# A change to a kernel

A Trainium2 kernel in raw Bass. Each change is traced through the code before it is run; then its result is given, and at the end why.

## The inputs

From the reference program:

~~~python
D_MODEL = 1024
BATCH = 1
SEQ = 512
DEPTH = 1
SB_HEADS = 16
SB_HEAD_DIM = 64
SB_WIDTH = SB_HEADS * SB_HEAD_DIM
RET_HEADS = 4
RET_QK_DIM = 256
RET_V_DIM = 2 * RET_QK_DIM
RET_QK_WIDTH = RET_HEADS * RET_QK_DIM
RET_V_WIDTH = RET_HEADS * RET_V_DIM
N_BRANCH = 2
BLOCK = 128
D_FF = -(-8 * D_MODEL // (3 * 256)) * 256
ROPE_BASE = 10000.0
EPS = 1e-6
N_MOD = 6
IN_SPLITS = (SB_WIDTH, 2 * SB_WIDTH, 3 * SB_WIDTH,
             3 * SB_WIDTH + RET_QK_WIDTH,
             3 * SB_WIDTH + 2 * RET_QK_WIDTH,
             3 * SB_WIDTH + 2 * RET_QK_WIDTH + RET_V_WIDTH,
             3 * SB_WIDTH + 2 * RET_QK_WIDTH + 2 * RET_V_WIDTH)
IN_WIDTH = 3 * SB_WIDTH + 2 * RET_QK_WIDTH + 2 * RET_V_WIDTH + N_BRANCH * D_MODEL
MEM_LEN = 256
MIX_WIDTH = D_MODEL
GDN_HEADS = 4
GDN_HEAD_DIM = 128
GDN_WIDTH = GDN_HEADS * GDN_HEAD_DIM
CFM_WIDTH = MIX_WIDTH - GDN_WIDTH
GDN_SHORT_CONV = 4
CHUNK = 64
CFM_KERNEL = 31
XATTN_HEADS = 4
D_FF_2 = 2816
FFN_CONV = 3
def setup_inputs(seed=0):
    out = dict(first_inputs(seed))
    for name, value in second_inputs(seed + 1).items():
        if name != "x":
            out[name + "_2"] = value
    return out
def setup_inputs(seed=0):
    import zlib
    import numpy as np
    out = dict(_drawn_inputs(seed))
    spreads = {}
    factors = {'g_norm1': 3.233,
     'b_branch': 8.0,
     'g_norm2': 3.221,
     'cfm_ln_b_2': 4.643,
     'ffn_conv_b_2': 3.966,
     'cfm_dw_b_2': 2.728}
    for name, (base, spread) in spreads.items():
        noise = np.random.default_rng([zlib.crc32(name.encode()), seed]).standard_normal(out[name].shape)
        drawn = base * np.exp(spread * noise) if base else spread * noise
        out[name] = jnp.asarray(drawn.astype(out[name].dtype))
    for name, factor in factors.items():
        out[name] = (out[name] * factor).astype(out[name].dtype)
    return out
~~~

## The kernel

This version passes the check below. Parts that the changes do not touch are left out, as marked.

~~~python
from contextlib import ExitStack, contextmanager
import numpy as np
import concourse.bass as bass
from concourse import mybir
F32 = mybir.dt.float32
F32R = mybir.dt.float32r
BF16 = mybir.dt.bfloat16
ALU = mybir.AluOpType
ACT = mybir.ActivationFunctionType
AX = mybir.AxisListType
P = 128
D = 1024
KT = D // P
T = 512
NB = T // P
EPS = 1e-6
UNIT = 1024
RING = 4
AHEAD = RING - 1
# ... lines 20 to 23 left out
RET_VT = 4
D_FF = 2816
FT = D_FF // P
N_MOD = 6
NEG = -1e30
MEM = 256
GDN_H = 4
CONV_G = 4
CONV_C = 31
CONV_F = 3
XH = 4
CFM_T = 4
CFM_SHARED = 9
DVE_TAPS = [(0, j) for j in range(7)] + [(3, j) for j in range(CFM_SHARED)] + [(0, j) for j in range(7, CONV_C)]
# ... lines 38 to 44 stand in the diff
TRI_ORDER = (0, 1, 3, 2)
class At:
# ... lines 47 to 61 left out
    def own(self, ins):
        ins.then_inc(self.sem, 1)
        self.at = self.at + 1
        self.eng.wait_ge(self.sem, self.at.val())
    def next(self, n=1):
        self.at = self.at + n
        self.eng.wait_ge(self.sem, self.at.val())
# ... lines 69 to 81 left out
PHASES = [
    ("sb_v", 8), ("sb_qk", 16), ("sb_out", 16), ("ret", 64), ("merge", 8), ("out", 8),
    ("ff_in", 44), ("ff_out", 24),
# ... lines 85 to 91 stand in the diff
LEVELS = 7
# ... lines 93 to 104 left out
U0, N_UNITS = starts(PHASES)
T0, _ = starts(TILES)
# ... lines 107 to 119 left out
    small = np.concatenate([
        np.ones((P, P)), s == t,
        -(s >= t).astype(f),
        (s < t).astype(f),
        (s <= t).astype(f),
    ], axis=1).astype(f)
# ... lines 126 to 129 left out
def build_program(nc, dram):
    ctx = ExitStack()
    with ctx:
# ... lines 133 to 147 left out
        x_at = at[0]
        x_hi = fixed("x_hi", (P, KT, T), F32R)
        x_lo = fixed("x_lo", (P, KT, T), F32R)
        cols = fixed("cols", (P, N_COLS))
        small = fixed("small", (P, N_SMALL))
# ... lines 153 to 156 left out
        eps = fixed("eps", (P, 2))
        two_sums = fixed("two_sums", (P, KT + 1))
# ... lines 159 to 165 left out
        rcol = fixed("rcol", (P, 32))
        spare = fixed("spare", (P, T))
        rs_sb = spare[:]
        norm_at = at[0]
        sqacc = fixed("sqacc", (P, T))
        sqt = fixed("sqt", (P, T))
        tn = fixed("tn", (P, 2, T))
        over = at[0]
        def overlay(start, *specs):
            out, o = [], start
            for name, shape, dt in specs:
                t, o = put(name, shape, dt, where=o)
                out.append(t)
            assert o <= nc.sbuf_usable_end, (specs, o - nc.sbuf_usable_end)
            return out, o
        gate_t = tn
        (ada0, adac0), _ = overlay(over, ("ada0", (P, 4, UNIT), F32), ("adac0", (P, 2, UNIT), F32))
# ... lines 183 to 199 left out
        (orh, orl, angles, adac, ada1), _ = overlay(
            o2, ("orh", (P, RET_VT, T), F32R), ("orl", (P, RET_VT, T), F32R),
            ("angles", (P, 2 * T), F32), ("adac", (P, UNIT), F32), ("ada1", (P, UNIT), F32))
        cos, sin = angles[:, 0:T], angles[:, T:2 * T]
        (m_hi,), _ = overlay(over, ("m_hi", (P, KT, T), F32R))
        (m_lo, mt), _ = overlay(o2, ("m_lo", (P, KT, T), F32R), ("mt", (P, 2, T), F32))
        (ht, h_hi, h_lo), _ = overlay(
            over, ("ht", (P, 2, T), F32), ("h_hi", (P, FT, T), F32R), ("h_lo", (P, FT, T), F32R))
        (qkvf, sgate, cfin, cfy, gb, gbt, egr, kb, kdec, bt, dect, xt3, gcols), _ = overlay(
            over, ("qkvf", (P, 12, T), F32), ("sgate", (P, GDN_H, T), F32), ("cfin", (P, CFM_T, T + CONV_C - 1), F32),
            ("cfy", (P, CFM_T, T), F32), ("gb", (P, T), F32), ("gbt", (P, NB, 36), F32), ("egr", (P, GDN_H, T), F32),
            ("kb", (P, GDN_H * T), F32), ("kdec", (P, GDN_H * T), F32), ("bt", (P, NB, T), F32), ("dect", (P, NB, T), F32),
            ("xt3", (P, T), F32), ("gcols", (P, 4, 16), F32))
        kf, vf, qf = qkvf[:, 0:4, :], qkvf[:, 4:8, :], qkvf[:, 8:12, :]
# ... lines 214 to 221 stand in the diff
        def product(m):
            return [sqacc[:], sqt[:], tn[:, 0, :], tn[:, 1, :], late[:, 0, :], late[:, 1, :], late[:, 2, :],
# ... lines 224 to 231 stand in the diff
            ("px", (P, 2, NB, MEM), F32), ("pxt", (P, 2, 2 * T), F32), ("xcols", (P, 2, 3, NB), F32))
        (xo_hi, xo_lo, yv_o), _ = overlay(over, ("xo_hi", (P, KT, T), F32R), ("xo_lo", (P, KT, T), F32R),
                                          ("yv_o", (P, KT, T), F32))
        msq = qx[:, 0:4, :].rearrange("p k n -> p (k n)")
        ht2 = sqt
        (g_hi, g_lo), _ = overlay(over, ("g_hi", (P, FT, T), F32R), ("g_lo", (P, FT, T), F32R))
        (yv2,), _ = overlay(x_at, ("yv2", (P, KT, T), F32))
        acc = ctx.enter_context(nc.psum_tensor("acc", [P, 2 * T], F32))
        aux = ctx.enter_context(nc.psum_tensor("aux", [P, 6 * T], F32))
        rs = aux[:, 5 * T:6 * T]
        def bank(t):
            b = t.slot(2)
            return acc[:, b * T:(b + 1) * T]
# ... lines 245 to 247 left out
        hi_ready, lo_ready, unit_used = sem("hi_ready"), sem("lo_ready"), sem("unit_used")
        acc_free = [sem("acc_free0"), sem("acc_free1")]
        S = {n: sem(n) for n in (
# ... lines 251 to 257 left out
            "log_a_ready", "prob_ready", "qk_hi_ready", "qk_ready", "vp_ready", "tile_done", "osb_hi_ready", "osb_ready",
# ... lines 259 to 265 stand in the diff
            "xz_done", "x_upd", "x_new", "qk_done", "at_ready", "wt_done", "nwt_ready", "vnew_done", "vnew_ready", "o_done",
            "o_ready", "s_done", "s_ready", "qe_ready", "cf_pool", "cf_dve", "cfsum_done", "cfc_ready", "cfsq_ready",
# ... lines 268 to 276 left out
        def _(sp_):
            def load(u):
                s = u.slot(RING)
                if u.i is not None or u.c >= RING:
                    sp_.wait_ge(lo_ready, (u + (1 - RING)).val())
# ... lines 282 to 302 left out
            sp_.wait_ge(S["osb_ready"], PAIRS)
            sp_.dma_start(angles[:], dram["tables"][:, 0:2 * T]).then_inc(S["tables_loaded"], 16)
            load_units(U0["sb_out"] + 4, U0["ret"])
            with sp_.Fori(0, RET_H) as i:
                for j in range(16):
                    if 6 <= j < 14:
                        n = At(2 * KT + j - 6, i, 8)
                        sp_.wait_ge(S["ada_used"], n.val())
# ... lines 311 to 313 left out
                    if j == 3:
                        sp_.wait_ge(S["decay_free"], i + 1)
                        sp_.dma_start(decay[:], dram["tables"][:, bass.ds(i * T + 2 * T, T)]
                                      ).then_inc(S["decay_loaded"], 16)
# ... lines 318 to 324 stand in the diff
                sp_.wait_ge(S["resid_ready"], k + 1)
                sp_.dma_start(dram["out"][:, k, :], resid[:, k, :]).then_inc(S["stored"], 16)
            sp_.wait_ge(S["stored"], 16 * KT)
        @block.gpsimd
        def _(pool):
# ... lines 330 to 375 left out
            pool.sem_inc(S["cf_pool"], 1)
# ... lines 377 to 390 left out
        def _(act):
            step = Count(act, S["act_step"])
            own = {n: Count(act, S[n]) for n in S}
            def f(out, in_, func=ACT.Copy, **kw):
                return nc.scalar.activation(out, in_, func, **kw)
            def split_hi(u):
                if u.i is None and u.c >= NU:
                    return
                s = u.slot(RING)
                act.wait_ge(raw_loaded[s], (u.div(RING).val() + 1) * 16)
                if u.i is not None or u.c >= RING:
                    act.wait_ge(unit_used, (u + (1 - RING)).val())
                f(w_hi[s][:], raw[s][:]).then_inc(hi_ready, 1)
# ... lines 404 to 409 stand in the diff
                    own["norm_hi"].own(f(x_hi[:, k, :], tn[:, k % 2, :], ACT.Identity,
                                         bias=mod[:, shift * KT + k:shift * KT + k + 1]))
# ... lines 412 to 561 left out
            with loop(act, FT // 2, [(own["gate_ready"], 2), (own["hidden_f"], 2), (own["hidden_hi"], 2)]) as i:
                for n in range(2):
                    u, t = At(U0["ff_in"] + 2 * n, i, 4), At(2 * n)
                    split_hi(u + AHEAD)
                    act.wait_ge(unit_used, (u + 1).val())
# ... lines 567 to 573 left out
            for j in range(24):
# ... lines 575 to 589 stand in the diff
                nc.scalar.sem_inc(acc_free[t.slot(2)], 1)
            def flat(x):
                return x.rearrange("p k n -> p (k n)")
            taps, made = list(POOL_TAPS), [0]
            def cfm_taps(m):
                for _ in range(min(m, len(taps))):
# ... lines 596 to 599 left out
                    if j == 0:
                        own["tap_ready"].own(f(cfy[:, n, :], x, ACT.Identity, scale=w,
                                               bias=cols[:, C0["cfm_b"] + n:C0["cfm_b"] + n + 1]))
# ... lines 603 to 667 left out
            for c in range(NB):
                own["x_turned"].next()
                act.wait_ge(unit_used, U0["gdn_in"] + 28)
                own["x_first"].own(f(xm[:, c, :], aux[:, c * T:(c + 1) * T]))
            assert made[0] <= LATE_TAPS
            for j in range(25, 28):
# ... lines 674 to 719 stand in the diff
            for n in range(6, 8):
                split_hi(At(U0["mix_out"] + n + AHEAD))
            root(1.0 / D)
            for n in range(KT):
                u, t = At(U0["kv"] + n), At(T0["kv"] + n)
                split_hi(u + AHEAD)
                act.wait_ge(unit_used, (u + 1).val())
# ... lines 727 to 743 left out
            XSC = (KT // XH * P) ** -0.5
# ... lines 745 to 788 left out
        def _(dve):
# ... lines 790 to 798 left out
            def take_rs():
                own["rs_ready"].next()
                step.own(V.tensor_copy(rs_sb, rs))
# ... lines 802 to 810 left out
            ready.own(V.tensor_scalar(negone_r[:], sm["ones"], -1.0, None, ALU.mult))
# ... lines 812 to 819 left out
            def invert():
                own["root_ready"].next()
                own["recip_ready"].own(V.reciprocal(rcol[:, 0:NB], rcol[:, 0:NB]))
# ... lines 823 to 837 left out
                def low(k):
                    own["norm_hi"].next()
                    own["x_ready"].own(V.scalar_tensor_tensor(x_lo[:, k, :], tn[:, k % 2, :], shift[:, k:k + 1],
                                                              x_hi[:, k, :].bitcast(F32), ALU.add, ALU.subtract))
# ... lines 842 to 869 left out
                def low(h):
                    own["sp_hi_ready"].next()
                    own["sp_split"].own(V.tensor_tensor(sp_lo[h][:], sp[h][:], sp_hi[h][:].bitcast(F32), ALU.subtract))
# ... lines 873 to 1018 left out
            for n in range(KT):
# ... lines 1020 to 1022 left out
                else:
                    dve.wait_ge(unit_used, U0["ff_out"] + 12 * (n // 4 + 1))
# ... lines 1025 to 1031 left out
                elif not last:
# ... lines 1033 to 1036 left out
                    else:
                        V.tensor_tensor(sqacc[:], sqacc[:], sqt[:], ALU.add).then_inc(S["sq_ready"], 1)
                        own["sq_ready"].skip(2)
# ... lines 1040 to 1047 stand in the diff
                return x.rearrange("p (h n) -> p h n", h=GDN_H)
            def spread(x):
                return x.rearrange("p (h a) -> p h a", a=1).broadcast_to([P, GDN_H, P])
            def repeat(x):
                return x.rearrange("p (a n) -> p a n", a=1).broadcast_to([P, GDN_H, P])
            def flat(x):
                return x.rearrange("p k n -> p (k n)")
            norm_g = [param("norm_g", n * KT, KT) for n in range(6)]
            def next_residual(y, gain, x_gain):
                own["rs_ready"].next()
                def low(k):
                    own["norm_hi"].next()
                    own["x_ready"].own(V.scalar_tensor_tensor(x_lo[:, k, :], resid[:, k, :], x_gain[:, k:k + 1],
                                                              x_hi[:, k, :].bitcast(F32), ALU.mult, ALU.subtract))
# ... lines 1062 to 1074 left out
            def normed_residual(y, gain, x_gain):
# ... lines 1076 to 1082 left out
                def low(k):
                    own["norm_hi"].next()
                    own["x_ready"].own(V.tensor_tensor(x_lo[:, k, :], tn[:, k % 2, :], x_hi[:, k, :].bitcast(F32),
                                                       ALU.subtract))
# ... lines 1087 to 1093 left out
            own["nega_ready"].next()
# ... lines 1095 to 1101 stand in the diff
            def final_norm(k):
                r = resid[:, k, :]
                step.own(V.scalar_tensor_tensor(r, r, param("g_final", k), aux[:, 4 * T:5 * T], ALU.mult, ALU.mult))
            taps = list(DVE_TAPS)
            def cfm_taps(m):
                for _ in range(min(m, len(taps))):
                    n, j = taps.pop(0)
                    x, w, y = cfin[:, n, j:j + T], param("cfm_conv", n * CONV_C + j), cfy[:, n, :]
                    if j == 0:
                        step.own(V.tensor_scalar(y, x, w, param("cfm_b", n), ALU.mult, ALU.add))
                    else:
                        ins = V.scalar_tensor_tensor(y, x, w, y, ALU.mult, ALU.add)
                        (own["cf_dve"] if not taps or (n, j) == (3, CFM_SHARED - 1) else step).own(ins)
            def cfm_tile(n):
                t = t0 + CFM + 2 * n
                dve.wait_ge(unit_used, U0["gdn_in"] + CFM + 2 * n + 1)
# ... lines 1118 to 1122 left out
                    own["gbt_ready"].own(V.tensor_copy(
                        gbt[:], aux[:, 5 * T:6 * T].rearrange("p (c n) -> p c n", c=NB)[:, :, 0:36]))
# ... lines 1125 to 1127 left out
                    own["gb_ready"].own(V.tensor_scalar(gb[0:GDN_H, :], abx[0:GDN_H, :], nega[0:GDN_H, 0:1], None, ALU.mult))
# ... lines 1129 to 1139 left out
            own["gc_seen"].own(V.tensor_scalar(ngc[:], aux[:, 5 * T:5 * T + 16], -1.0, None, ALU.mult))
# ... lines 1141 to 1234 left out
            step.own(V.tensor_copy(egl.rearrange("p (c h) -> p h c", c=NB), egr[:, :, P - 1:T:P]))
# ... lines 1236 to 1242 stand in the diff
            for n in range(n_solve):
                if n + 1 < n_solve:
# ... lines 1245 to 1251 stand in the diff
                if n < n_solve - NB:
                    own["x_upd"].own(V.tensor_tensor(xm[:, c, :], xm[:, c, :], aux[:, (2 + b) * T:(3 + b) * T], ALU.subtract))
                else:
                    own["x_upd"].own(V.tensor_tensor(xt[c], xt[c], aux[:, (4 + b) * T:(5 + b) * T], ALU.subtract))
# ... lines 1256 to 1305 stand in the diff
                free(t)
                step.own(V.tensor_tensor(sqt[:], dst, dst, ALU.mult))
                step.own(V.tensor_tensor(sqacc[:], sqacc[:], sqt[:], ALU.add))
            def end_squares():
# ... lines 1310 to 1328 stand in the diff
            invert()
            next_residual(yv, norm_g[1], norm_g[2])
            for n in range(KT):
                dve.wait_ge(unit_used, U0["xq"] + n + 1)
# ... lines 1333 to 1365 left out
                sublayer_tile(At(T0["xo"] + n), yv_o[:, n, :])
# ... lines 1367 to 1402 left out
        def _(pe):
# ... lines 1404 to 1407 left out
            def wait_bank(t):
                if t.i is not None or t.c >= 2:
                    pe.wait_ge(acc_free[t.slot(2)], t.div(2).val())
            def weights(u):
                pe.wait_ge(lo_ready, (u + 1).val())
                return w_hi[u.slot(RING)], w_lo[u.slot(RING)]
            def three(out, a_hi, a_lo, b_hi, b_lo, first, last):
                M(out, a_hi, b_hi, start=first, stop=False)
                M(out, a_hi, b_lo, start=False, stop=False)
                return M(out, a_lo, b_hi, start=False, stop=last)
            def wt(w, k):
                return w[:, k * P:(k + 1) * P]
            def pair_tiles(u, t, hi, lo, ready):
                wait_bank(t)
                wait_bank(t + 1)
                w = [weights(u), weights(u + 1)]
                for k in range(KT):
                    ready.next()
                    for j, (wh, wl) in enumerate(w):
                        m = three(bank(t + j), wt(wh, k), wt(wl, k), hi[:, k, :], lo[:, k, :], k == 0, k == KT - 1)
                        if k == KT - 1:
                            m.then_inc(unit_used, 1)
# ... lines 1430 to 1436 left out
            def tile(u, t, hi, lo, width=T, extra=0):
                wait_bank(t)
                wh, wl = weights(u)
                for k in range(KT):
                    if extra and k == KT - 1:
                        weights(u + extra)
                    m = three(bank(t)[:, 0:width], wt(wh, k), wt(wl, k), hi[:, k, :], lo[:, k, :], k == 0, k == KT - 1)
                m.then_inc(unit_used, 1 + extra)
# ... lines 1445 to 1456 left out
            def column_sums(at_, sources, blocks=NB):
                for k, src in enumerate(sources):
                    for b in range(blocks):
                        m = M(aux[:, at_ + b:at_ + b + 1], src[:, b * P:(b + 1) * P], ones[:, 0:1],
                              start=k == 0 and b == 0, stop=k == len(sources) - 1, skip_group_check=True)
                return m
            def spread(at_, col, blocks=NB):
                for b in range(blocks):
                    m = M(aux[:, at_ + b * P:at_ + (b + 1) * P], rcol[:, col + b:col + b + 1].broadcast_to([P, P]), ident,
                          start=True, stop=True)
                return m
            def stat(sources=None):
                if sources is None:
                    own["sq_ready"].next()
                column_sums(5 * T, sources or [sqacc]).then_inc(S["stat_ready"], 1)
            def spread_rs():
                own["recip_ready"].next()
                spread(5 * T, 0).then_inc(S["rs_ready"], 1)
# ... lines 1475 to 1489 left out
            token_tiles(At(0), (0, 1, 2, 3), ready=own["x_ready"])
# ... lines 1491 to 1616 left out
            def down(phase, t0, hi, lo):
# ... lines 1618 to 1620 left out
                with pe.Fori(0, 2) as i:
                    for n in range(4):
                        t = At(t0 + n, i, 4)
                        wait_bank(t)
                        for k in range(FT):
# ... lines 1626 to 1629 left out
                            if at_ % KT == 0 or k == 0:
                                wh, wl = weights(u)
                            m = three(bank(t), wt(wh, at_ % KT), wt(wl, at_ % KT), hi[:, k, :], lo[:, k, :],
                                      k == 0, k == FT - 1)
                            if at_ == 4 * FT - 1:
                                weights(u + 1)
                                m.then_inc(unit_used, 2)
                            elif at_ % KT == KT - 1:
                                m.then_inc(unit_used, 1)
# ... lines 1639 to 1641 left out
            g0, t0 = At(U0["gdn_in"]), At(T0["gdn_in"])
# ... lines 1643 to 1655 stand in the diff
            wh, wl = weights(g0)
            for k in range(KT):
                if k == 4:
                    two_stats()
# ... lines 1660 to 1669 stand in the diff
            for c in range(NB):
                m = nc.tensor.transpose(aux[:, 5 * T + c * P:5 * T + (c + 1) * P], gb[:, c * P:(c + 1) * P], ident)
            m.then_inc(S["gb_turned"], 1)
# ... lines 1673 to 1678 left out
            def mask_row(c):
                own["egr_ready"].next()
                for h in range(GDN_H):
                    m = M(aux[:, c * T + h * P:c * T + (h + 1) * P], ident_b[:], causal_b[:], start=False, stop=True,
                          skip_group_check=True)
# ... lines 1684 to 1696 left out
            def head_sums(at_, src):
                for h in range(GDN_H):
                    m = column_sums(at_ + h * NB, [src[:, h * T:(h + 1) * T]])
                return m
            def head_spread(heads, first):
                for n, h in enumerate(heads):
                    m = spread((first + n) * T, h * NB)
                m.then_inc(S["hs_ready"], 1)
# ... lines 1705 to 1774 left out
            def each(bk, lhs, rhs):
                for h in range(GDN_H):
                    hh = slice(h * P, (h + 1) * P)
                    m = M(aux[:, bk * T + h * P:bk * T + (h + 1) * P], lhs[:, hh], rhs[:, hh], start=True, stop=True)
                return m
            n_solve = (LEVELS - 1) * NB
            early = n_solve - NB
            def update(n):
# ... lines 1783 to 1791 stand in the diff
                if n >= 2:
# ... lines 1793 to 1796 left out
            for n in range(n_solve):
# ... lines 1798 to 1803 left out
                each(n % 2, bt[:, n % NB, :], xm[:, n % NB, :]).then_inc(S["zz_done"], 1)
# ... lines 1805 to 1814 left out
            def within(c):
                if c:
                    own["at_ready"].next()
                for h in range(GDN_H):
                    m = M(aux[:, 2 * T + h * P:2 * T + (h + 1) * P], kf[:, h, c * P:(c + 1) * P],
                          qf[:, h, c * P:(c + 1) * P], start=True, stop=True)
# ... lines 1821 to 1829 stand in the diff
                          start=h == 0, stop=c == 0, skip_group_check=True)
                if c:
                    own["nwt_ready"].next()
# ... lines 1833 to 1843 stand in the diff
                pe.wait_ge(S["at_ready"], c + 1)
                if c:
                    pe.wait_ge(S["o_ready"], c)
                for h in range(GDN_H):
                    hh, out = slice(h * P, (h + 1) * P), aux[:, 3 * T + h * P:3 * T + (h + 1) * P]
                    m = M(out, vn[:, hh], att[c % 2][:, hh], start=True, stop=c == 0)
                    if c:
                        m = M(out, before[:, hh], egr[:, h, c * P:(c + 1) * P], start=False, stop=True)
# ... lines 1852 to 1879 stand in the diff
                tile(At(U0["kv"] + n), At(T0["kv"] + n), mem_hi, mem_lo, width=MEM)
                if n == 0:
                    spread_rs()
            token_tiles(At(U0["kv"] + 8), (0, 1), mem_hi, mem_lo)
            stat()
            token_tiles(At(U0["kv"] + 12), (2, 3), mem_hi, mem_lo)
            spread_rs()
            own["x_ready"].next(KT)
            tiles("xq", KT, T0["xq"], x_hi, x_lo)
# ... lines 1889 to 1924 left out
            tiles("xo", KT, T0["xo"], xo_hi, xo_lo, first=4)
# ... lines 1926 to 1970 left out
    heads = []
# ... lines 1972 to 2012 left out
    tables, small, halves = shape_tables()
# ... lines 2014 to 2021 left out
def kernel(**inputs):
# ... lines 2023 to 2026 left out
    dram = {n: nc.dram_tensor(f"in_{n}", a.shape, mybir.dt.from_np(a.dtype), kind="ExternalInput").ap()
            for n, a in arrays.items()}
    dram["out"] = nc.dram_tensor("out", (P, KT, T), F32, kind="ExternalOutput").ap()
# ... lines 2030 to 2033 left out
~~~

## The check

Each version is built for the chip and then run in the instruction-level simulator with its race detector on. The run must end, and the outputs must be finite and agree with the reference within bounds. A version can fail by a data race, a semaphore race, a deadlock, NaN or inf, wrong values, a read of memory that it has not written, or a refusal by the build. The simulator fills memory that was never written with NaN and refuses most reads of bytes that still belong to an earlier tile. The race detector takes semaphore waits and drains, with what follows from them, as order. Queue order serves between TensorE's matmuls and transposes, except in the row-tile case below; on another engine it does not order a compute instruction's write after an earlier compute instruction's read, whatever the distance. It also counts as data races, when nothing orders them, two engines on one PSUM bank and 32-partition quadrant, reads included; two matmuls from different row tiles of one tiling mode into one bank and quadrant; and two Pool instructions in which different Q7 cores both read or both write the same 16 partitions, the cores being counted from each operand's start partition. A wait on an engine's compute instruction covers its earlier compute instructions. Most reads of SBUF or PSUM bytes last written under another tensor's name are refused, padding included.

## Change 1, to the kernel above

~~~diff
--- before.py
+++ after.py
@@ -38,7 +38,6 @@
 POOL_TAPS = [(n, j) for n in (1, 2, 3) for j in range(CFM_SHARED if n == 3 else 0, CONV_C)]
 EARLY_POOL = 2
 TN_TAPS, LATE_TAPS = 8, 42
-X_MIX = 32
 TRI_AT = (0, 512, 1024, 896)
 TRI_W = tuple(T - P * j for j in range(NB))
 TRI = sum(TRI_W)
@@ -85,7 +84,7 @@
     ("gdn_in", 28), ("mix_out", 8), ("kv", 16), ("xq", 8), ("xo", 8), ("up", 44), ("down", 24),
 ]
 TILES = [
-    ("first", 188), ("gdn_in", 25), ("mix_out", 8), ("kv", 8), ("xq", 8), ("x_val", 8), ("xo", 8),
+    ("first", 188), ("gdn_in", 25), ("mix_out", 6), ("kv", 8), ("xq", 8), ("x_val", 8), ("xo", 8),
     ("up", 44), ("down", 8),
 ]
 AB, CFM, KVQ, GATE = 0, 1, 9, 21
@@ -214,8 +213,8 @@
         abx, abt = kb[:, 0:T], kb[:, T:2 * T]
         xt = [sqacc[:], sqt[:], gb[:], xt3[:]]
         ngc, egc, bg, egl = [gcols[:, n, :] for n in range(4)]
-        (xm, att2, state2, solve), _ = overlay(x_at, ("xm", (P, NB, T), F32), ("att2", (P, 2, T), F32),
-                                               ("state2", (P, 2, T), F32), ("solve", (P, 4, T), F32))
+        (xm, zs), _ = overlay(x_at, ("xm", (P, NB, T), F32), ("zs", (P, 2, T), F32))
+        nwt, vnew = [bt[:, 0, :], bt[:, 1, :]], [bt[:, 2, :], bt[:, 3, :]]
         late = put("late", (P, 4, T), F32, where=x_at + 24 * 1024)[0]
         def product_at(m):
             return m % 2 if m < TN_TAPS else 2 + m % 2 if m < LATE_TAPS else 2 + (m - LATE_TAPS) % 6
@@ -224,8 +223,8 @@
                     late[:, 3, :]][product_at(m)]
         def product_used(m):
             return max([n + 1 for n in range(m) if product_at(n) == product_at(m)], default=0)
-        att = [att2[:, 0, :], att2[:, 1, :]]
-        state = [state2[:, 0, :], state2[:, 1, :]]
+        att = [kb[:, 0:T], kb[:, T:2 * T]]
+        state = [spare[:], sqacc[:]]
         (memf, mem_hi, mem_lo, yv, kmt, vm, qx, px, pxt, xcols), _ = overlay(
             over, ("memf", (P, KT, MEM), F32), ("mem_hi", (P, KT, MEM), F32R), ("mem_lo", (P, KT, MEM), F32R),
             ("yv", (P, KT, T), F32), ("kmt", (P, KT, MEM), F32), ("vm", (P, 2, D), F32), ("qx", (P, KT, T), F32),
@@ -259,7 +258,7 @@
             "gate_ready", "msb_ready", "qk_rot", "rv_ready", "rsc_done", "rsc_ready", "oraw_ready",
             "oprod_ready", "orh_ready", "or_ready", "merged_f", "merged_hi", "merged",
             "resid_ready", "hidden_f", "hidden_hi", "hidden",
-            "mem_loaded", "nega_ready", "ab_ready", "gb_ready", "gb_turned", "gbt_ready", "gc_done", "egc_ready", "gc_seen",
+            "xg_ready", "xc_ready", "on_hi", "mem_loaded", "nega_ready", "ab_ready", "gb_ready", "gb_turned", "gbt_ready", "gc_done", "egc_ready", "gc_seen",
             "logits_ready", "scaled", "tap_made", "conv_ready", "kvq_ready", "gsq_ready", "gstat_done", "groot_ready", "k_normed", "q_normed",
             "cfin_ready", "gc_row", "egr_ready", "gc_masked", "dec_ready", "beta_row", "kb_ready",
             "kk_done", "xt_ready", "x_turned", "x_first", "kv_turned", "kv_token", "zz_done", "zs_ready",
@@ -318,7 +317,6 @@
             rest = U0["ret"] + 64
             load_units(rest, U0["mix_out"] + 4)
             sp_.wait_ge(S["gdn_over"], 1)
-            sp_.wait_ge(S["x_ready"], X_MIX)
             sp_.dma_start(memf[:], dram["mem"]).then_inc(S["mem_loaded"], 16)
             load_units(U0["mix_out"] + 4, NU)
             for k in range(KT):
@@ -404,6 +402,9 @@
             def root(scale):
                 own["stat_ready"].next()
                 own["root_ready"].own(f(rcol[:, 0:NB], rs[:, 0:NB], ACT.Sqrt, scale=scale, bias=eps[:, 0:1]))
+            def roots(sums, scale, dst, done, small=0):
+                step.own(f(sums, sums, ACT.Ln, scale=scale, bias=eps[:, small:small + 1]))
+                done.own(f(dst, sums, ACT.Exp, scale=-0.5))
             def norm_hi(shift):
                 for k in range(KT):
                     own["normed"].next()
@@ -575,15 +576,16 @@
                 split_hi(At(U0["ff_out"] + j + AHEAD))
                 if j == 8:
                     own["nega_ready"].own(f(nega[0:GDN_H, 0:1], cols[0:GDN_H, C0["a_log"]:C0["a_log"] + 1], ACT.Exp))
-                    nc.scalar.preload_act_table_set("sqrt_and_others")
+                    nc.scalar.preload_act_table_set("natural_log_exp_and_others")
                 if j in next_hi:
                     k = next_hi[j]
                     own["res_ready"].next()
                     own["norm_hi"].own(f(x_hi[:, k, :], resid[:, k, :], scale=gain1[:, k:k + 1]))
             f(sqt[:], resid[:, KT - 1, :], ACT.Square).then_inc(S["sq_ready"], 1)
             own["stat_ready"].next()
-            step.own(f(rcol[:, 0:NB], rs[:, 1:2 * NB:2], ACT.Sqrt, scale=1.0 / D, bias=eps[:, 1:2]))
-            own["root_ready"].own(f(rcol[:, NB:2 * NB], rs[:, 0:2 * NB:2], ACT.Sqrt, scale=1.0 / D, bias=eps[:, 0:1]))
+            roots(rs, 1.0 / D, rs_sb, own["rs_ready"], small=1)
+            own["stat_ready"].next()
+            roots(aux[:, 4 * T:5 * T], 1.0 / D, aux[:, 4 * T:5 * T], own["rs_ready"])
             norm_g = [cols[:, C0["norm_g"] + n * KT:C0["norm_g"] + (n + 1) * KT] for n in range(6)]
             g0, t0 = At(U0["gdn_in"]), At(T0["gdn_in"])
             def free(t):
@@ -674,46 +676,69 @@
                 split_hi(g0 + j + AHEAD)
                 cfm_taps(1)
             for n in range((LEVELS - 1) * NB):
-                cfm_taps(1 + n % 2)
+                cfm_taps(2 if n % 4 else 1)
                 if n < (LEVELS - 2) * NB:
                     own["x_turned"].next()
                     own["x_new"].own(f(xt[n % NB], aux[:, (4 + n % 2) * T:(5 + n % 2) * T]))
+            cfm_taps(len(taps))
+            split_hi(At(U0["mix_out"] + AHEAD))
+            def chunk(x, c):
+                return x[:, 0:GDN_H, c * P:(c + 1) * P]
+            def head_rows(b):
+                return aux[:, b * T:(b + 1) * T].rearrange("p (h n) -> p h n", h=GDN_H)
+            def new_values(c):
+                own["vnew_done"].next()
+                own["vnew_ready"].own(f(vnew[c % 2], aux[:, T:2 * T]))
             def w_turned(c):
                 own["wt_done"].next()
-                own["nwt_ready"].own(f(solve[:, c % 2, :], aux[:, 0:T], scale=-1.0))
-            for c in range(NB):
-                own["vnew_done"].next()
-                own["vnew_ready"].own(f(solve[:, 2 + c % 2, :], aux[:, T:2 * T]))
-                if c + 1 < NB:
-                    w_turned(c + 1)
-                cfm_taps(1)
+                own["nwt_ready"].own(f(nwt[c % 2], aux[:, 0:T], scale=-1.0))
+            def take_output(c):
                 own["o_done"].next()
-                own["o_ready"].own(f(vf[:, :, c * P:(c + 1) * P],
-                                     aux[:, 3 * T:4 * T].rearrange("p (h n) -> p h n", h=GDN_H)))
-                cfm_taps(2)
-            own["osq_ready"].own(f(kdec[:], flat(vf), ACT.Square))
-            cfm_taps(len(taps))
-            own["ostat_done"].next()
-            own["groot_ready"].own(f(rcol[:, 0:16], aux[:, 4 * T:4 * T + 16], ACT.Sqrt, bias=eps[:, 0:1], scale=1.0 / P))
-            own["cfc_ready"].next()
-            own["cfsq_ready"].own(f(kb[:], flat(cfy[:, :, :]), ACT.Square))
-            for k in range(GDN_H):
-                if k == 2:
-                    root(1.0 / (CFM_T * P))
+                own["o_ready"].own(f(chunk(vf, c), head_rows(3)))
+                own["osq_ready"].own(f(kdec[:, c * T:(c + 1) * T].rearrange("p (h n) -> p h n", h=GDN_H), chunk(vf, c),
+                                       ACT.Square))
+            def output_root(c):
+                own["ostat_done"].next()
+                roots(rs, 1.0 / P, rs, own["hrecip_ready"])
+            def output_hi(c):
                 own["on_ready"].next()
-                own["norm_hi"].own(f(x_hi[:, k, :], vf[:, k, :]))
+                own["on_hi"].own(f(chunk(x_hi, c), chunk(vf, c)))
+            new_values(0)
+            w_turned(1)
+            take_output(0)
+            new_values(1)
+            w_turned(2)
+            output_root(0)
+            take_output(1)
+            output_hi(0)
+            for k in range(CFM_T):
+                own["cfc_ready"].next()
+                own["cfsq_ready"].own(f(cfin[:, k, 0:T], cfy[:, k, :], ACT.Square))
+            new_values(2)
+            w_turned(3)
+            output_root(1)
+            take_output(2)
+            output_hi(1)
+            own["stat_ready"].next()
+            roots(bank(At(T0["mix_out"] + 1)), 1.0 / (CFM_T * P), bank(At(T0["mix_out"] + 1)), own["rs_ready"])
+            new_values(3)
+            output_root(2)
+            take_output(3)
             for k in range(CFM_T):
                 own["cfn_ready"].next()
                 step.own(f(cfy[:, k, :], cfy[:, k, :], ACT.Silu, bias=cols[:, C0["ln_b"] + k:C0["ln_b"] + k + 1]))
                 own["norm_hi"].own(f(x_hi[:, GDN_H + k, :], cfy[:, k, :]))
-            split_hi(At(U0["mix_out"] + AHEAD))
+                if k == 0:
+                    output_hi(2)
+            output_root(3)
+            output_hi(3)
             act.wait_ge(S["mem_loaded"], 16)
             own["memsq_ready"].own(f(msq, flat(memf[:, :, :]), ACT.Square))
-            for n in range(1, 4):
-                split_hi(At(U0["mix_out"] + n + AHEAD))
+            split_hi(At(U0["mix_out"] + 1 + AHEAD))
+            split_hi(At(U0["mix_out"] + 2 + AHEAD))
             own["memstat_done"].next()
-            own["memroot_ready"].own(f(rcol[:, 0:2], aux[:, 4 * T:4 * T + 2], ACT.Sqrt, scale=1.0 / D, bias=eps[:, 0:1]))
-            for n in range(4, 6):
+            roots(aux[:, 4 * T:4 * T + MEM], 1.0 / D, aux[:, 4 * T:4 * T + MEM], own["memroot_ready"])
+            for n in range(3, 6):
                 split_hi(At(U0["mix_out"] + n + AHEAD))
             own["memn_ready"].next()
             own["mem_hi_ready"].own(f(mem_hi[:], memf[:]))
@@ -1040,8 +1065,6 @@
                 own["norm_hi"].next()
                 own["x_ready"].own(V.scalar_tensor_tensor(x_lo[:, n, :], r, gain1[:, n:n + 1], x_hi[:, n, :].bitcast(F32),
                                                           ALU.mult, ALU.subtract))
-            own["root_ready"].next()
-            own["recip_ready"].own(V.reciprocal(rcol[:, 0:2 * NB], rcol[:, 0:2 * NB]))
             def param(name, k=0, n=1):
                 return cols[:, C0[name] + k:C0[name] + k + n]
             def heads(x):
@@ -1095,7 +1118,7 @@
             step.own(V.tensor_scalar(nega[0:GDN_H, 0:1], nega[0:GDN_H, 0:1], -1.0, None, ALU.mult))
             step.own(V.memset(gb[:], 0.0))
             step.own(V.memset(cfin[:, :, 0:CONV_C - 1], 0.0))
-            take_rs()
+            own["rs_ready"].next()
             dve.wait_ge(unit_used, U0["gdn_in"] + 1)
             evict(tn[:, 1, :], t0, own["logits_ready"])
             own["rs_ready"].next()
@@ -1236,7 +1259,7 @@
             gate_tile(3)
             def keep_halves(n):
                 own["zz_done"].next()
-                own["zs_ready"].own(V.tensor_tensor(heads(solve[:, n % 2, :]), heads(aux[:, (n % 2) * T:(n % 2 + 1) * T]),
+                own["zs_ready"].own(V.tensor_tensor(heads(zs[:, n % 2, :]), heads(aux[:, (n % 2) * T:(n % 2 + 1) * T]),
                                                     repeat(halves[:, 1 + n // NB, :]), ALU.mult))
             n_solve = (LEVELS - 1) * NB
             keep_halves(0)
@@ -1245,7 +1268,7 @@
                     keep_halves(n + 1)
                 if n in (3, 7, 11, 15):
                     query_decay(n // 4)
-                elif n % 2 == 0:
+                elif n % 2 == 0 or n > 16:
                     cfm_taps(1)
                 own["xz_done"].next()
                 c, b = n % NB, n % 2
@@ -1256,50 +1279,57 @@
             def within(c):
                 own["qk_done"].next()
                 own["at_ready"].own(V.tensor_tensor(att[c % 2], aux[:, 2 * T:3 * T], dect[:, c, :], ALU.mult))
+            def chunk(x, c):
+                return x[:, 0:GDN_H, c * P:(c + 1) * P]
+            def next_state(c):
+                after, add = state[c % 2], aux[:, 4 * T:5 * T]
+                if c == 0:
+                    own["s_done"].next()
+                    own["s_ready"].own(V.tensor_copy(after, add))
+                    return
+                if c >= 2:
+                    dve.wait_ge(S["o_done"], c)
+                step.own(V.tensor_tensor(heads(after), heads(state[(c + 1) % 2]), spread(egl[:, c * 4:c * 4 + 4]), ALU.mult))
+                own["s_done"].next()
+                own["s_ready"].own(V.tensor_tensor(after, after, add, ALU.add))
+            def gated_output(c):
+                own["hrecip_ready"].next()
+                o = chunk(vf, c)
+                step.own(V.scalar_tensor_tensor(o, o, param("gdn_g"), heads(rs), ALU.mult, ALU.mult))
+                own["on_ready"].own(V.tensor_tensor(o, o, chunk(sgate, c), ALU.mult))
+            def output_low(c):
+                own["on_hi"].next()
+                own["xg_ready"].own(V.tensor_tensor(chunk(x_lo, c), chunk(vf, c), chunk(x_hi, c).bitcast(F32), ALU.subtract))
             within(0)
-            for c in range(NB):
-                if c + 1 < NB:
-                    after, add = state[c % 2], aux[:, 4 * T:5 * T]
-                    if c == 0:
-                        own["s_done"].next()
-                        own["s_ready"].own(V.tensor_copy(after, add))
-                    else:
-                        if c >= 2:
-                            dve.wait_ge(S["o_done"], c)
-                        step.own(V.tensor_tensor(heads(after), heads(state[(c + 1) % 2]), spread(egl[:, c * 4:c * 4 + 4]),
-                                                 ALU.mult))
-                        own["s_done"].next()
-                        own["s_ready"].own(V.tensor_tensor(after, after, add, ALU.add))
-                    within(c + 1)
-                cfm_taps(5)
             cfm_taps(len(taps))
-            own["groot_ready"].next()
-            own["hrecip_ready"].own(V.reciprocal(rcol[:, 0:16], rcol[:, 0:16]))
+            next_state(0)
+            within(1)
+            next_state(1)
+            within(2)
+            gated_output(0)
             own["cfsum_done"].next()
             for k in range(CFM_T):
-                ins = V.scalar_tensor_tensor(cfy[:, k, :], aux[:, 5 * T:6 * T], -1.0 / (CFM_T * P), cfy[:, k, :],
-                                             ALU.mult, ALU.add)
-                (step if k < CFM_T - 1 else own["cfc_ready"]).own(ins)
-            def low(k, src):
-                own["norm_hi"].next()
-                own["x_ready"].own(V.tensor_tensor(x_lo[:, k, :], src, x_hi[:, k, :].bitcast(F32), ALU.subtract))
-            own["hs_ready"].next()
-            for k in range(GDN_H):
-                if k == 2:
-                    invert()
-                step.own(V.scalar_tensor_tensor(vf[:, k, :], vf[:, k, :], param("gdn_g"), aux[:, k * T:(k + 1) * T],
-                                                ALU.mult, ALU.mult))
-                own["on_ready"].own(V.tensor_tensor(vf[:, k, :], vf[:, k, :], sgate[:, k, :], ALU.mult))
-                if k:
-                    low(k - 1, vf[:, k - 1, :])
-            low(GDN_H - 1, vf[:, GDN_H - 1, :])
+                own["cfc_ready"].own(V.scalar_tensor_tensor(cfy[:, k, :], bank(At(T0["mix_out"])), -1.0 / (CFM_T * P),
+                                                            cfy[:, k, :], ALU.mult, ALU.add))
+            next_state(2)
+            output_low(0)
+            within(3)
+            gated_output(1)
+            output_low(1)
             own["rs_ready"].next()
             for k in range(CFM_T):
-                own["cfn_ready"].own(V.scalar_tensor_tensor(cfy[:, k, :], cfy[:, k, :], param("ln_g", k), rs,
-                                                            ALU.mult, ALU.mult))
-                if k:
-                    low(GDN_H + k - 1, cfy[:, k - 1, :])
-            low(KT - 1, cfy[:, CFM_T - 1, :])
+                own["cfn_ready"].own(V.scalar_tensor_tensor(cfy[:, k, :], cfy[:, k, :], param("ln_g", k),
+                                                            bank(At(T0["mix_out"] + 1)), ALU.mult, ALU.mult))
+                if k == 0:
+                    gated_output(2)
+            for k in range(CFM_T):
+                own["norm_hi"].next()
+                own["xc_ready"].own(V.tensor_tensor(x_lo[:, GDN_H + k, :], cfy[:, k, :], x_hi[:, GDN_H + k, :].bitcast(F32),
+                                                    ALU.subtract))
+                if k == 1:
+                    output_low(2)
+            gated_output(3)
+            output_low(3)
             V.sem_inc(S["gdn_over"], 1)
             def sublayer_tile(t, dst):
                 step.own(V.tensor_copy(dst, bank(t)))
@@ -1310,19 +1340,24 @@
                 V.sem_inc(S["sq_ready"], 1)
                 own["sq_ready"].skip()
             step.own(V.memset(sqacc[:], 0.0))
+            def sublayer_sums(dst):
+                step.own(V.tensor_tensor(sqt[:], dst, dst, ALU.mult))
+                step.own(V.tensor_tensor(sqacc[:], sqacc[:], sqt[:], ALU.add))
             for n in range(KT):
                 dve.wait_ge(unit_used, U0["mix_out"] + n + 1)
-                sublayer_tile(At(T0["mix_out"] + n), yv[:, n, :])
-                if n == 3:
+                if n in (2, 3):
+                    b = (0, 2)[n - 2]
+                    step.own(V.tensor_copy(yv[:, n, :], aux[:, b * T:(b + 1) * T]))
+                    sublayer_sums(yv[:, n, :])
+                else:
+                    sublayer_tile(At(T0["mix_out"] + (n if n < 2 else n - 2)), yv[:, n, :])
+                if n == 4:
                     own["memroot_ready"].next()
-                    own["hrecip_ready"].own(V.reciprocal(rcol[:, 0:2], rcol[:, 0:2]))
-                elif n == 4:
-                    own["hs_ready"].next()
                     for k in range(KT):
                         ins = V.scalar_tensor_tensor(memf[:, k, :], memf[:, k, :], param("mem_g", k),
                                                      aux[:, 4 * T:4 * T + MEM], ALU.mult, ALU.mult)
                         (step if k < KT - 1 else own["memn_ready"]).own(ins)
-                elif n == 6:
+                elif n == 5:
                     own["mem_hi_ready"].next()
                     own["mem_ready"].own(V.tensor_tensor(mem_lo[:], memf[:], mem_hi[:].bitcast(F32), ALU.subtract))
             end_squares()
@@ -1643,13 +1678,11 @@
             tri = small[:, SM0["tri"]:SM0["tri"] + P]
             def two_stats():
                 own["sq_ready"].next(2)
-                for k, (src, w, n) in enumerate(((sqacc, two_sums[:, KT:KT + 1], 0), (spare, two_sums[:, KT:KT + 1], 1),
-                                                 (sqt, two_sums[:, KT:KT + 1], 0), (sqt, two_sums[:, KT - 1:KT], 1))):
-                    for b in range(NB):
-                        at_ = 5 * T + 2 * b + n
-                        m = M(aux[:, at_:at_ + 1], src[:, b * P:(b + 1) * P], w, start=k == 0 and b == 0,
-                              stop=k >= 2, skip_group_check=True)
-                m.then_inc(S["stat_ready"], 1)
+                one, last = two_sums[:, KT:KT + 1].broadcast_to([P, P]), two_sums[:, KT - 1:KT].broadcast_to([P, P])
+                M(rs, one, spare[:], start=True, stop=False)
+                M(rs, last, sqt[:], start=False, stop=True).then_inc(S["stat_ready"], 1)
+                M(aux[:, 4 * T:5 * T], one, sqacc[:], start=True, stop=False)
+                M(aux[:, 4 * T:5 * T], one, sqt[:], start=False, stop=True).then_inc(S["stat_ready"], 1)
             def gdn_tile(n, extra=0):
                 tile(g0 + n, t0 + n, x_hi, x_lo, extra=extra)
             wait_bank(t0)
@@ -1660,10 +1693,7 @@
                 own["x_ready"].next()
                 m = three(bank(t0), wt(wh, k), wt(wl, k), x_hi[:, k, :], x_lo[:, k, :], k == 0, k == KT - 1)
             m.then_inc(unit_used, 1)
-            own["recip_ready"].next()
-            spread(5 * T, 0).then_inc(S["rs_ready"], 1)
             gdn_tile(1)
-            spread(4 * T, NB).then_inc(S["rs_ready"], 1)
             gdn_tile(2)
             gdn_tile(3)
             own["gb_ready"].next()
@@ -1783,9 +1813,9 @@
                 c, b = n % NB, n % 2
                 own["zs_ready"].next()
                 if n < early:
-                    each(2 + b, xt[c], solve[:, b, :]).then_inc(S["xz_done"], 1)
+                    each(2 + b, xt[c], zs[:, b, :]).then_inc(S["xz_done"], 1)
                 else:
-                    each(4 + b, solve[:, b, :], xt[c]).then_inc(S["xz_done"], 1)
+                    each(4 + b, zs[:, b, :], xt[c]).then_inc(S["xz_done"], 1)
             def turn_back(n):
                 c, b = n % NB, 4 + n % 2
                 pe.wait_ge(S["x_upd"], n + 1)
@@ -1821,9 +1851,28 @@
                 m.then_inc(S["qk_done"], 1)
             def w_turned(c):
                 each(0, kb[:, c * T:(c + 1) * T], xt[c]).then_inc(S["wt_done"], 1)
+            def output_sums(c):
+                own["osq_ready"].next()
+                if c:
+                    own["on_ready"].next()
+                M(rs, ones, kdec[:, c * T:(c + 1) * T], start=True, stop=True).then_inc(S["ostat_done"], 1)
+            mix_t = At(T0["mix_out"])
+            def channel_mean():
+                own["cf_dve"].next(2)
+                own["cf_pool"].next()
+                wait_bank(mix_t)
+                for k in range(CFM_T):
+                    m = M(bank(mix_t), ones, cfy[:, k, :], start=k == 0, stop=k == CFM_T - 1)
+                m.then_inc(S["cfsum_done"], 1)
+            def channel_squares():
+                wait_bank(mix_t + 1)
+                for k in range(CFM_T):
+                    own["cfsq_ready"].next()
+                    m = M(bank(mix_t + 1), ones, cfin[:, k, 0:T], start=k == 0, stop=k == CFM_T - 1)
+                m.then_inc(S["stat_ready"], 1)
             within(0)
             for c in range(NB):
-                vn, before = solve[:, 2 + c % 2, :], state[(c + 1) % 2]
+                vn, before = vnew[c % 2], state[(c + 1) % 2]
                 for h in range(GDN_H):
                     hh = slice(h * P, (h + 1) * P)
                     m = M(aux[:, T + h * P:T + (h + 1) * P], xt[c][:, hh], vf[:, h, c * P:(c + 1) * P],
@@ -1833,11 +1882,15 @@
                     own["s_ready"].next()
                     for h in range(GDN_H):
                         hh = slice(h * P, (h + 1) * P)
-                        m = M(aux[:, T + h * P:T + (h + 1) * P], solve[:, c % 2, hh], before[:, hh], start=False, stop=True,
+                        m = M(aux[:, T + h * P:T + (h + 1) * P], nwt[c % 2][:, hh], before[:, hh], start=False, stop=True,
                               skip_group_check=True)
                 m.then_inc(S["vnew_done"], 1)
                 if c + 1 < NB:
                     w_turned(c + 1)
+                if c:
+                    output_sums(c - 1)
+                if c == 1:
+                    channel_mean()
                 own["vnew_ready"].next()
                 if c + 1 < NB:
                     each(4, kdec[:, c * T:(c + 1) * T], vn).then_inc(S["s_done"], 1)
@@ -1852,28 +1905,28 @@
                 m.then_inc(S["o_done"], 1)
                 if c + 1 < NB:
                     within(c + 1)
-            own["osq_ready"].next()
-            head_sums(4 * T, kdec).then_inc(S["ostat_done"], 1)
-            own["cf_dve"].next(2)
-            own["cf_pool"].next()
-            for k in range(CFM_T):
-                m = M(rs, ones, cfy[:, k, :], start=k == 0, stop=k == CFM_T - 1)
-            m.then_inc(S["cfsum_done"], 1)
-            own["hrecip_ready"].next()
-            head_spread(range(GDN_H), 0)
-            own["cfsq_ready"].next()
-            stat([kb[:, k * T:(k + 1) * T] for k in range(CFM_T)])
-            spread_rs()
-            u, t = At(U0["mix_out"]), At(T0["mix_out"])
-            pair_tiles(u, t, x_hi, x_lo, own["x_ready"])
-            tile(u + 2, t + 2, x_hi, x_lo)
+                if c == 2:
+                    channel_squares()
+            mix_u = At(U0["mix_out"])
+            mix_banks = [bank(mix_t), bank(mix_t + 1), aux[:, 0:T], aux[:, 2 * T:3 * T]]
+            mix_w = [weights(mix_u + n) for n in range(4)]
+            own["xc_ready"].next(CFM_T)
+            for k in range(GDN_H, KT):
+                for out, (wh, wl) in zip(mix_banks, mix_w):
+                    three(out, wt(wh, k), wt(wl, k), x_hi[:, k, :], x_lo[:, k, :], k == GDN_H, False)
+                if k == GDN_H:
+                    output_sums(NB - 1)
+            own["xg_ready"].next(NB)
+            for out, (wh, wl) in zip(mix_banks, mix_w):
+                for k in range(GDN_H):
+                    m = three(out, wt(wh, k), wt(wl, k), x_hi[:, k, :], x_lo[:, k, :], False, k == GDN_H - 1)
+                m.then_inc(unit_used, 1)
             own["memsq_ready"].next()
-            column_sums(4 * T, [msq[:, k * MEM:(k + 1) * MEM] for k in range(KT)], 2).then_inc(S["memstat_done"], 1)
-            tile(u + 3, t + 3, x_hi, x_lo)
-            own["hrecip_ready"].next()
-            spread(4 * T, 0, 2).then_inc(S["hs_ready"], 1)
+            for k in range(KT):
+                m = M(aux[:, 4 * T:4 * T + MEM], ones, msq[:, k * MEM:(k + 1) * MEM], start=k == 0, stop=k == KT - 1)
+            m.then_inc(S["memstat_done"], 1)
             for n in range(4, 8):
-                tile(u + n, t + n, x_hi, x_lo)
+                tile(mix_u + n, mix_t + (n - 2), x_hi, x_lo)
             stat()
             own["mem_ready"].next()
             for n in range(KT):
~~~

### Trace

1. Hunks in order.
- X_MIX and the SP wait on it go. mix_out tiles change from 8 to 6.
- att2/state2/solve go. zs takes x_at+8K..12K, nwt/vnew lie in bt, att in kb, state in spare/sqacc.
- New semaphores are xg_ready, xc_ready and on_hi.
- ACT gains roots (Ln, Exp) and a per-chunk chain.
- DVE gains next_state, gated_output and output_low per chunk.
- two_stats writes full rows into banks 5 and 4.
- PE gains output_sums, channel_mean and channel_squares, and a four-unit mix block over acc and aux banks 0 and 2.
- Memory statistics go into bank 4.

2. Tile numbers. mix_t = 188+25 = 213, so bank(mix_t) is acc bank 1 and mix_t+1 is bank 0. wait_bank(213) asks acc_free[1] >= 106, and tiles 1,3..211 are 106. wait_bank(214) asks 107, and tiles 0..212 give 107. Units 0,1 use 213,214; units 2,3 use aux; units 4..7 use 215..218 (`mix_t + (n - 2)`). DVE reads the same way and frees six. kv starts at 219 against 221, so parity holds.

3. two_stats. Are the sums the same? Bank 5 gets one·spare + last·sqt, the old column n=1 with eps 1. Bank 4 gets sqacc+sqt with eps 0. Both match. ACT then writes spare; PE's read of spare precedes the increment of stat_ready, so that is ordered. The row form removes both the reciprocal and the spread, and root_ready/recip_ready lose increment and wait together. stat_ready has two increments and two waits.

4. `done.own` on rs_ready and hrecip_ready. PE and DVE raised these before, and ACT's own counter may still start at 0, so its wait may be too weak. Does anything lean on it? After an Exp, ACT next touches that bank only past a new increment from PE, such as ostat_done, stat_ready or x_turned, and PE's write there waits on_ready or another DVE step. DVE's counts follow all its earlier waits and own increments, and its `own["hrecip_ready"].next()` gates the reads. The weak wait carries no order that is needed. Left-out later PE waits on hrecip_ready, if any, cannot be judged.

5. Overlaid bytes. att[1] is kb[:,T:2T], which w_turned(1) reads. DVE writes it after qk_done 2, which PE issues after w_turned(1) and completes in order. att[0] on kb[:,0:T]: w_turned is never called with 0. Blocks 2 and 3 of kb stay intact. state[1] = sqacc = xt[0]: the first write is next_state(1), after qk_done 2, past PE's c=0 read of xt[0]. state[0] is rewritten at next_state(2) behind `wait_ge(S["o_done"], c)` = 2, which covers c=1's reads.

6. nwt/vnew in bt. The last bt read is the solve at n=23, earlier on PE than vnew_done 1. nwt[1] is written for c=1 and c=3; wt_done 3 follows c=1's read. vnew[0] is reused at c=2 after c=0's reads. kdec chunk c is squared over only after o_done c+1, which follows each(4). All are written before being read.

7. Deadlock by hand.
- PE c=0: vnew_done 1, wt_done 1, vnew_ready 1, s_done 1, at_ready 1, o_done 1, qk_done 2.
- PE c=1: needs nwt 1 and s_ready 1, then osq 1 (take_output(0)), cf_dve/cf_pool (both tap lists emptied first), vnew 2, at_ready 2, o_ready 1.
- DVE: next_state(0), within(1), next_state(1), within(2), gated_output(0) (hrecip from output_root(0)), then cfc ×4. ACT reaches cfc after output_hi(0).
- PE c=2: output_sums(1) needs osq 2 and on_ready 1, both made; then vnew 3 after ACT's squares, s_done 3, o_done 3, qk_done 4, squares.
- ACT: output_root(1), take_output(2), then output_hi(1) needs on_ready 2. DVE gives it after next_state(2), output_low(0), within(3).
- PE c=3: nwt 3, s_ready 3, osq 3, on_ready 2, vnew 4, o_ready 3.
- Tail: xc_ready 4 needs norm_hi 1..4 and, through output_low(2), on_hi 3. output_sums(3) needs osq 4 and on_ready 3, and gated_output(3) follows, then xg_ready 4. There is no cycle.

8. Units. Four weights need mix+3 split; ACT's `split_hi(At(U0["mix_out"] + AHEAD))` waits for unit_used = mix_u, met by gdn_in. memf comes after those loads. Splits mix+4, +5 ask mix+1, +2, from the block. Splits mix+6..8 ask up to mix+5, from tile 4, whose weights and bank are ready. memstat_done precedes tile 4. DVE n=4 then meets memroot_ready, and n=5 meets mem_hi_ready. The Pool lo lines are left out.

9. PSUM sharing. Bank 5: output_sums(c) waits on_ready c, so DVE has finished reading; output_sums(0) follows at_ready 1, past x_upd 24. Bank 4: memstat follows s_ready 3. Banks 0 and 2 in the mix block follow nwt_ready 3 and at_ready 4. acc banks hold mean and variance until cfn, and xc_ready comes later on DVE. Each accumulation starts on its own bank, and output_sums in the middle uses another. Every DVE instruction has one PSUM tensor.

10. x_hi/x_lo. x_hi[0:4] covers xm and x_hi[4:8] covers zs; both are dead before within(0). x_lo[4:8] covers late; Pool's reads end at cf_pool, then cfsum_done, then DVE. x_lo[0:4] is unclaimed. The four chunks write all columns of tiles 0..3, as F32R.

11. memf over kf without X_MIX: gdn_over follows DVE's waited output_low(3), and at_ready 4 covers the kf reads. msq at 56K..64K falls on egr and kb; ACT has waited o_done 4, after PE's last reads of both. yv at 24K..40K covers sgate and cfin, read out before unit_used mix_u+1.

12. Values. Head sums over P with scale 1/P and the layout `(h n)` agree with heads(rs). Variance is squares of centred cfy over 512, eps 0. Exp(-0.5·Ln) is the inverse root; the Trainium skill's ScalarE page gives exp about 165 ULP, small.

13. Weighing: no fault was met on the printed lines. The riskiest new access is DVE writing att over kb, closed by `own["qk_done"].next()` after w_turned(1). What remains is the mixed counting of hrecip_ready in unseen lines. The forecast is a pass.

Verdict before the run: it passes the check (chance of passing: 80 in 100).

### Result

The version passed the check. It also gave the right result on a Trainium2 chip.

## Why change 1 passed

A near version failed with a data race:

~~~text
RaceCondition: Single-core race (core 0)
WRITE(kb_127) without proper synchronization with prior op READ(kb_127) which is PE instruction #6386, but this WRITE is only synchronized with PE instructions through #6377.
Prior Instruction I-9752 :  PE Matmult out=[dt.float32@aux_set:[[3072, 128], [1, 128]]] in=[dt.float32@gb_124_set:[[512, 128], [1, 128]], dt.float32@kb_127_set+1024:[[2048, 128], [1, 128]]] start_tensor_calc=True stop_tensor_calc=True tile_size=(128, 128) tile_position=(0, 0) 
[cut]
~~~

From that version to this one:

~~~diff
--- before.py
+++ after.py
@@ -39,5 +39,4 @@
 EARLY_POOL = 2
 TN_TAPS, LATE_TAPS = 8, 42
-X_MIX = 32
 TRI_AT = (0, 512, 1024, 896)
 TRI_W = tuple(T - P * j for j in range(NB))
@@ -226,5 +225,5 @@
             return max([n + 1 for n in range(m) if product_at(n) == product_at(m)], default=0)
         att = [kb[:, 0:T], kb[:, T:2 * T]]
-        state = [spare[:], kb[:, 2 * T:3 * T]]
+        state = [spare[:], sqacc[:]]
         (memf, mem_hi, mem_lo, yv, kmt, vm, qx, px, pxt, xcols), _ = overlay(
             over, ("memf", (P, KT, MEM), F32), ("mem_hi", (P, KT, MEM), F32R), ("mem_lo", (P, KT, MEM), F32R),
@@ -319,5 +318,4 @@
             load_units(rest, U0["mix_out"] + 4)
             sp_.wait_ge(S["gdn_over"], 1)
-            sp_.wait_ge(S["x_ready"], X_MIX)
             sp_.dma_start(memf[:], dram["mem"]).then_inc(S["mem_loaded"], 16)
             load_units(U0["mix_out"] + 4, NU)
~~~

The placement most easily broken is the recurrent state, which is written over operands that TensorE still reads. This version has `state = [spare[:], sqacc[:]]`, and `sqacc` is also `xt[0]`. PE's last read of `xt[0]` is the new-value product of chunk 0, since `w_turned` is called only for 1 to 3. The first write of `state[1]` is in `next_state(1)`, after `within(1)` has waited for the second `qk_done`. PE raises that one at the end of chunk 0, so the read is covered.

The near version had `state = [spare[:], kb[:, 2 * T:3 * T]]`. Its message names a PE read of `kb` at element 1024 = 2T, with `gb` (`xt[2]`) and output at the start of `aux`. That is `w_turned(2)`, `each(0, kb[:, c * T:(c + 1) * T], xt[c])`, issued in chunk 1 after the second `qk_done`. `next_state(1)` waits for `o_done` only if `c >= 2`, so its multiply could overwrite `kb` block 2 before that read. The writer is likely this DVE multiply, as the message does not name it. The deciding rule is the check's: a write needs semaphore order after an earlier read on another engine.

`att` on `kb` blocks 0 and 1 is safe: block 0 has no `w_turned` reader, and `w_turned(1)` precedes the second `qk_done`.

The trace in hindsight. The forecast was right. Step 5 decided it: it placed `state[1]` on `xt[0]`, put the first write after `qk_done` 2, and noted that blocks 2 and 3 of `kb` stay intact; block 2 is the one the near version put `state[1]` on. The recounts hold: tiles 213 to 218, `acc_free` 106 and 107, `kv` at 219, `msq` at 56K to 64K. Step 13 ranked `att` over `kb` first, a neighbour of the tested hazard. Step 4 guessed at the starting count of ACT's `own`, and steps 4 and 8 left unseen lines open. The pass settles those doubts for the checker, and the correct chip result shows no harm in that run.

To carry over. When a scratch or state buffer is moved onto matmul operands, list for each block its last TensorE read, and check that the semaphore count the first overwriting instruction has waited for is raised after that read, not one chunk earlier.
